# A change to a kernel

A Trainium2 kernel in Tile. Each change is traced through the code before it is run; then its result is given, and at the end why.

## The inputs

From the reference program:

~~~python
D_MODEL = 1024
BATCH = 1
SEQ = 512
DEPTH = 1
MOBA_HEADS = 8
MOBA_HEAD_DIM = 64
MOBA_BLOCK = 256
MOBA_TOPK = 3
MOBA_Q_CHUNK = 16
RET_HEADS = 8
RET_QK_DIM = 64
RET_V_DIM = 128
RET_CHUNK = 128
D_FF = 4 * D_MODEL
ROPE_THETA = 10000.0
EPS = 1e-6
MOBA_W = MOBA_HEADS * MOBA_HEAD_DIM
RET_QK_W = RET_HEADS * RET_QK_DIM
RET_V_W = RET_HEADS * RET_V_DIM
IN_SPLITS = (MOBA_W, MOBA_W, MOBA_W, RET_QK_W, RET_QK_W, RET_V_W, RET_V_W, D_MODEL, D_MODEL)
IN_WIDTH = 3 * MOBA_W + 2 * RET_QK_W + 2 * RET_V_W + 2 * D_MODEL
N_ADA = 6
kernel_name = "hybrid_moba_retention_adaln_block"
_drawn_inputs = setup_inputs
def setup_inputs(seed: int = 0) -> dict:
    key = jax.random.key(seed)
    ks = jax.random.split(key, 16)
    f32 = jnp.float32
    def nrm(k, shape, fan_in):
        return jax.random.normal(k, shape, f32) * (fan_in ** -0.5)
    return {
        "x": jax.random.normal(ks[0], (BATCH, SEQ, D_MODEL), f32),
        "c": jax.random.normal(ks[1], (BATCH, D_MODEL), f32),
        "ln1_w": 1.0 + 0.02 * jax.random.normal(ks[2], (DEPTH, D_MODEL), f32),
        "ln2_w": 1.0 + 0.02 * jax.random.normal(ks[3], (DEPTH, D_MODEL), f32),
        "w_ada": nrm(ks[4], (DEPTH, D_MODEL, N_ADA * D_MODEL), D_MODEL),
        "b_ada": 0.02 * jax.random.normal(ks[5], (DEPTH, N_ADA * D_MODEL), f32),
        "w_in": nrm(ks[6], (DEPTH, D_MODEL, IN_WIDTH), D_MODEL),
        "ret_gn_w": 1.0 + 0.02 * jax.random.normal(ks[7], (DEPTH, RET_V_W), f32),
        "w_moba_o": nrm(ks[8], (DEPTH, MOBA_W, D_MODEL), MOBA_W),
        "w_ret_o": nrm(ks[9], (DEPTH, RET_V_W, D_MODEL), RET_V_W),
        "w_out": nrm(ks[10], (DEPTH, D_MODEL, D_MODEL), D_MODEL),
        "w_ff1": nrm(ks[11], (DEPTH, D_MODEL, D_FF), D_MODEL),
        "w_ff2": nrm(ks[12], (DEPTH, D_FF, D_MODEL), D_FF),
        "final_norm_w": 1.0 + 0.02 * jax.random.normal(ks[13], (D_MODEL,), f32),
    }
def setup_inputs(seed=0):
    import zlib
    import numpy as np
    out = dict(_drawn_inputs(seed))
    spreads = {}
    factors = {'ln1_w': 5.173, 'ln2_w': 13.841, 'ret_gn_w': 21.781, 'final_norm_w': 7.516}
    for name, (base, spread) in spreads.items():
        noise = np.random.default_rng([zlib.crc32(name.encode()), seed]).standard_normal(out[name].shape)
        drawn = base * np.exp(spread * noise) if base else spread * noise
        out[name] = __import__('jax').numpy.asarray(drawn.astype(out[name].dtype))
    for name, factor in factors.items():
        out[name] = (out[name] * factor).astype(out[name].dtype)
    return out
~~~

## The kernel

This version passes the check below. Parts that the changes do not touch are left out, as marked.

~~~python
from collections import deque
from contextlib import ExitStack, nullcontext
import concourse.bass as bass
import concourse.tile as tile
from concourse import bass_utils, mybir
from concourse._compat import with_exitstack
F32 = mybir.dt.float32
F32R = mybir.dt.float32r
AF = mybir.ActivationFunctionType
ALU = mybir.AluOpType
AX = mybir.AxisListType
P = 128
D = 1024
S = 512
NT = S // P
NK = D // P
DFF = 4096
HD = 64
EPS = 1e-6
MQ, MK, MV, RQ, RK, RV, RG, GA, GR = 0, 512, 1024, 1536, 2048, 2560, 3584, 4608, 5632
@with_exitstack
def block_kernel(
# ... lines 23 to 29 left out
    b_ada: bass.AP,
    w_in: bass.AP,
    ret_gn_w: bass.AP,
    w_moba_o: bass.AP,
    w_ret_o: bass.AP,
    w_out: bass.AP,
    w_ff1: bass.AP,
    w_ff2: bass.AP,
    final_norm_w: bass.AP,
    k_rope: bass.AP,
    k_decay: bass.AP,
    k_cap: bass.AP,
    k_ident: bass.AP,
    out: bass.AP,
):
    nc = tc.nc
    w_ada, w_in, w_moba_o, w_ret_o, w_out, w_ff1, w_ff2 = (
        w[0] for w in (w_ada, w_in, w_moba_o, w_ret_o, w_out, w_ff1, w_ff2)
    )
    xs, outs = x[0], out[0]
    ACT, DVE, POOL, PE = nc.scalar, nc.vector, nc.gpsimd, nc.tensor
    dma = nc.sync.dma_start
    def pool(name, side="left"):
        stack = ExitStack()
        p = stack.enter_context(tc.tile_pool(name=name, bufs=1, side=side, reuse_waits="tile"))
        return stack, p
    psum = ctx.enter_context(tc.tile_pool(name="psum", bufs=1, space=bass.MemoryType.PSUM))
    def ps(tag):
        return psum.tile([P, 512], F32, name=f"ps_{tag}", tag=tag, bufs={"acc": 4, "S": 2, "PT": 1, "O": 1}[tag])
    g_stack, G = pool("G")
    ctx.enter_context(g_stack)
    h_stack, H = pool("H")
    hh = [H.tile([P, S], F32R, name=f"hh{j}", tag=f"hh{j}") for j in range(NK)]
    hl = [H.tile([P, S], F32R, name=f"hl{j}", tag=f"hl{j}") for j in range(NK)]
    z_stack, Z = pool("Z", "right")
    vm_stack, VM = pool("VM", "right")
    st_stack, ST = pool("start")
    ident = G.tile([P, P], F32, name="ident")
    dma(ident, k_ident)
    crow = ST.tile([8, P], F32, name="crow")
    dma(crow, c[0].rearrange("(a b) -> a b", b=P))
    params = ST.tile([72, P], F32, name="params")
    cap = G.tile([P, P], F32, name="cap")
    def load_params():
        for row, src in ((0, ln1_w), (8, ln2_w), (16, ret_gn_w), (24, b_ada)):
            n = src.shape[1] // P
            dma(params[row : row + n, :], src[0].rearrange("(a b) -> a b", b=P))
        dma(cap, k_cap)
    ones = G.tile([P, P], F32R, name="ones")
    ones32 = ST.tile([P, P], F32, name="ones32")
    POOL.memset(ones32, 1.0)
    DVE.tensor_copy(ones, ones32)
    mhalf = G.tile([P, 1], F32, name="mhalf")
    POOL.memset(mhalf, -0.5)
    epsc = G.tile([P, 1], F32, name="epsc")
    POOL.memset(epsc, EPS)
    c_ps = ps("O")
    PE.transpose(c_ps[:, :8], crow, ident[:8, :8])
    ccol = ST.tile([P, 8], F32, name="ccol")
    DVE.tensor_copy(ccol, c_ps[:, :8])
    csig = ST.tile([P, 8], F32, name="csig")
    ACT.activation(csig, ccol, AF.Sigmoid)
    cact = G.tile([P, 8], F32, name="cact")
    DVE.tensor_mul(cact, ccol, csig)
    cols = G.tile([P, 72], F32, name="cols")
    cols1 = G.tile([P, 72], F32, name="cols1")
    def param_columns():
        cols_ps = ps("O")
        PE.transpose(cols_ps[:, :72], params, ident[:72, :72])
        DVE.tensor_copy(cols, cols_ps[:, :72])
        DVE.tensor_scalar_add(cols1, cols, 1.0)
    def ln1c(j):
        return cols[:, j : j + 1]
    def ln2c(j):
        return cols[:, 8 + j : 9 + j]
    def gnc(j):
        return cols[:, 16 + j : 17 + j]
    def badac(i, j, plus1=False):
        return (cols1 if plus1 else cols)[:, 24 + 8 * i + j : 25 + 8 * i + j]
    pieces = [0]
    def load_raw(parts, width=1024):
        raw = G.tile([P, 1024], F32, name="raw", tag="raw", bufs=3)
        for view, src in parts:
            dma(view(raw), src)
        return raw
    def load_w(parts, width=1024, lo_engine=None, pool=G):
        raw = load_raw(parts)
        hi = pool.tile([P, 1024], F32R, name="whi", tag="whi", bufs=4 if pool is G else 2)
        lo = pool.tile([P, 1024], F32R, name="wlo", tag="wlo", bufs=4 if pool is G else 2)
        ACT.activation(hi[:, :width], raw[:, :width], AF.Copy)
        pieces[0] += 1
        eng = lo_engine or POOL
        eng.tensor_sub(lo[:, :width], raw[:, :width], hi[:, :width].bitcast(F32))
        return hi, lo
    def v3(t, n):
        return t.rearrange("p (k n) -> p k n", n=n)
    def rows(w, k0, nk, c0, n):
        return w[k0 * P : (k0 + nk) * P, c0 : c0 + n].rearrange("(k p) n -> p k n", p=P)
    def load_256(w, k0, c0):
        hi, lo = load_w([(lambda t: v3(t, 256), rows(w, k0, 4, c0, 256))])
        return v3(hi, 256), v3(lo, 256)
    def load_pair(w, k0, ca, cb):
        hi, lo = load_w(
            [
                (lambda t: v3(t, 256)[:, :, 0:P], rows(w, k0, 4, ca, P)),
                (lambda t: v3(t, 256)[:, :, P:256], rows(w, k0, 4, cb, P)),
            ]
        )
        return v3(hi, 256), v3(lo, 256)
    def load_512(w, k0, c0):
        hi, lo = load_w([(lambda t: v3(t, 512), rows(w, k0, 2, c0, 512))])
        return v3(hi, 512), v3(lo, 512)
    def mm3(o, lh, ll, rh, rl, first, last):
        PE.matmul(o, lh, rh, start=first, stop=False)
        PE.matmul(o, lh, rl, start=False, stop=False)
        PE.matmul(o, ll, rh, start=False, stop=last)
    def split(src, hi, lo, eh, el):
        if eh is ACT:
            ACT.activation(hi, src, AF.Copy)
        else:
            eh.tensor_copy(hi, src)
        return el.tensor_sub(lo, src, hi.bitcast(F32)).ins
    def token_rstd(work, ss, t, tag):
        r = work.tile([P, 2], F32, name="rstd", tag=tag, bufs=4)
        POOL.tensor_scalar(r[:, 0:1], ss, 1.0 / D, EPS, op0=ALU.mult, op1=ALU.add)
        POOL.tensor_tensor(r[:, 1:2], r[:, 0:1], mhalf, op=ALU.pow)
        return r[:, 1:2]
    def ada_cols(hi, lo, n0, dst):
        PE.matmul(dst, hi[:, n0 : n0 + P], ones[:, 0:2], start=True, stop=False)
        PE.matmul(dst, lo[:, n0 : n0 + P], ones[:, 0:2], start=False, stop=True)
    acc_mv = [ps("acc") for _ in range(NT)]
    acc_q0, acc_k0 = ps("S"), ps("S")
    wada_v = w_ada.rearrange("(k p) (i n) -> p k i n", p=P, n=D)
    def load_ada(j, parts=((0, 8),)):
        t = ST.tile([P, 8, 2, P], F32, name="wada", tag="wada", bufs=3)
        for k0, k1 in parts:
            for i in range(2):
                dma(t[:, k0:k1, i, :], wada_v[:, k0:k1, i, j * P : (j + 1) * P])
        return t
    xt = [ST.tile([P, D], F32, name=f"x{t}") for t in range(NT)]
    wada0 = load_ada(0)
    for t in range(NT):
        dma(xt[t], xs[t * P : (t + 1) * P, :])
        if t == 0:
            load_params()
    param_columns()
    for t in range(NT):
        sq = ST.tile([P, D], F32, name="sq", tag="sq", bufs=1)
        ss = ST.tile([P, 1], F32, name="ss", tag="ss", bufs=4)
# ... lines 179 to 181 left out
    def shift_scale(j, wa):
        acc = ST.tile([P, 256], F32, name="adaacc", tag="adaacc", bufs=2)
        wav = wa.rearrange("p k a n -> p k (a n)")
        DVE.tensor_scalar(acc, wav[:, 0, :], cact[:, 0:1], None, op0=ALU.mult)
        for k in range(1, 8):
            DVE.scalar_tensor_tensor(acc, wav[:, k, :], cact[:, k : k + 1], acc, op0=ALU.mult, op1=ALU.add)
        ahi = ST.tile([P, 256], F32R, name="adahi", tag="adahi", bufs=2)
        alo = ST.tile([P, 256], F32R, name="adalo", tag="adalo", bufs=2)
        split(acc, ahi, alo, ACT, DVE)
        cp = ps("O")
        ada_cols(ahi, alo, 0, cp[:, 0:2])
        ada_cols(ahi, alo, P, cp[:, 2:4])
        return cp
    def load_first(j):
        return load_w(
            [
                (lambda t: t[:, 0:512], w_in[j * P : (j + 1) * P, MV : MV + 512]),
                (lambda t: t[:, 512:640], w_in[j * P : (j + 1) * P, MQ : MQ + P]),
                (lambda t: t[:, 640:768], w_in[j * P : (j + 1) * P, MK : MK + P]),
            ],
            768,
            POOL,
        )
    def h_tile(j, cp):
        mod = ST.tile([P, 2], F32, name="mod", tag="mod", bufs=3)
        DVE.tensor_scalar(mod[:, 0:1], cp[:, 0:1], badac(0, j), None, op0=ALU.add)
        DVE.tensor_scalar(mod[:, 1:2], cp[:, 2:3], badac(1, j, True), ln1c(j), op0=ALU.add, op1=ALU.mult)
        tp = ps("PT")
        for t in range(NT):
            PE.transpose(tp[:, t * P : (t + 1) * P], xt[t][:, j * P : (j + 1) * P], ident)
        h32 = ST.tile([P, S], F32, name="h32", tag="h32", bufs=2)
        ACT.activation(h32, tp, AF.Identity, bias=mod[:, 0:1], scale=mod[:, 1:2])
        split(h32, hh[j], hl[j], ACT, DVE)
    w = load_first(0)
    ada = [wada0, load_ada(1)]
    cps = [shift_scale(0, ada[0])]
    ada.append(load_ada(2))
    cps.append(shift_scale(1, ada[1]))
    h_tile(0, cps[0])
    for j in range(NK):
        hi, lo = w
        if j + 3 < NK:
            ada.append(load_ada(j + 3))
        if j + 1 < NK:
            w = load_first(j + 1)
        if j + 2 < NK:
            cps.append(shift_scale(j + 2, ada[j + 2]))
        if j + 1 < NK:
            h_tile(j + 1, cps[j + 1])
        for t in range(NT):
            ts = slice(t * P, (t + 1) * P)
            mm3(acc_mv[t], hh[j][:, ts], hl[j][:, ts], hi[:, 0:512], lo[:, 0:512], j == 0, j == NK - 1)
        for a, c0 in ((acc_q0, 512), (acc_k0, 640)):
            mm3(a, hi[:, c0 : c0 + P], lo[:, c0 : c0 + P], hh[j], hl[j], j == 0, j == NK - 1)
    st_stack.close()
    a1_stack, A1 = pool("A1")
    def tmp32(name):
        tag, bufs = {
            "sw": ("rt", 2), "roped": ("rt", 2), "tmp": ("hd", 1), "osq": ("hd", 1), "sig": ("sig", 2),
        }.get(name, ("sig", 2))
        return A1.tile([P, S], F32, name=name, tag=tag, bufs=bufs)
    def proj_chunks(accs, ws, nk, bh, bl):
        for g, (hi, lo) in enumerate(ws):
            for i in range(2):
                if not accs[i:]:
                    accs.append(ps("acc"))
                cs = slice(i * P, (i + 1) * P)
                for k4 in range(4):
                    k = 4 * g + k4
                    mm3(accs[i], hi[:, k4, cs], lo[:, k4, cs], bh[k], bl[k], k == 0, k == nk - 1)
                yield
    def proj_256(w, c0, nk, bh, bl):
        accs = []
        for _ in proj_chunks(accs, [load_256(w, k0, c0) for k0 in range(0, nk, 4)], nk, bh, bl):
            pass
        return accs
    queue = deque()
    def fill(n):
        while n and queue:
            for task in list(queue)[:2]:
                if task not in primed:
                    primed.append(task)
                    next(task)
            if next(queue[0], "done") == "done":
                queue.popleft()
            else:
                n -= 1
    primed = []
    def project_256(w, c0, nk, bh, bl, end):
        ws = [load_256(w, k0, c0) for k0 in range(0, nk, 4)]
        yield
        accs, n = [], 0
        for _ in proj_chunks(accs, ws, nk, bh, bl):
            n += 1
            if n == nk // 2:
                end(accs)
            yield
    def project_pair(i):
        c0, c1 = (MQ, MK) if i < 4 else (RQ, RK)
        j = i % 4
        ws = [load_pair(w_in, k0, c0 + j * P, c1 + j * P) for k0 in (0, 4)]
        yield
        pair[i] = []
        yield from proj_chunks(pair[i], ws, NK, hh, hl)
    pair = {0: (acc_q0, acc_k0)}
    def rope(a, tab):
        sw, t = tmp32("sw"), tmp32("roped")
        for q0, q1 in ((0, 32), (32, 0), (64, 96), (96, 64)):
            ACT.activation(sw[q0 : q0 + 32, :], a[q1 : q1 + 32, :], AF.Copy)
        DVE.tensor_mul(t, a, tab[:, 0, :])
        POOL.tensor_mul(sw, sw, tab[:, 1, :])
        DVE.tensor_add(t, t, sw)
        return t
    def stack_q(t):
        q = A1.tile([P, 2, S], F32R, name="qs", tag="qs", bufs=2)
        for s in range(2):
            own, other = slice(64 * s, 64 * s + 64), slice(64 - 64 * s, 128 - 64 * s)
            DVE.tensor_copy(q[own, s, :], t[own, :])
            DVE.tensor_sub(q[other, s, :], t[own, :], q[own, s, :].bitcast(F32))
        return q
    def stack_k(t):
        kh = A1.tile([P, 2, S], F32R, name="kh", tag="kh", bufs=2)
        kl = A1.tile([P, S], F32R, name="kl", tag="kl", bufs=2)
        for s in range(2):
            own, other = slice(64 * s, 64 * s + 64), slice(64 - 64 * s, 128 - 64 * s)
            DVE.tensor_copy(kh[own, s, :], t[own, :])
            DVE.tensor_copy(kh[other, s, :], t[own, :])
            DVE.tensor_sub(kl[own, :], t[own, :], kh[own, s, :].bitcast(F32))
        return kh, kl
    def rope_table(i):
        tab = A1.tile([P, 2, S], F32, name="rope", tag="rope", bufs=1)
        dma(tab, k_rope[i].rearrange("a p s -> p a s"))
        return tab
    vm = []
    for t in range(NT):
        v = VM.tile([P, 8, P], F32R, name=f"vm{t}")
        src = acc_mv[t].rearrange("p (h d) -> p h d", d=HD)
        ACT.activation(v[:, :, 0:HD], src, AF.Copy)
        DVE.tensor_sub(v[:, :, HD:P], src, v[:, :, 0:HD].bitcast(F32))
        vm.append(v)
    ah, al = [None] * 4, [None] * 4
    qk = [None] * 8
    tabs = {}
    def rotate_q(i):
        qk[i] = [stack_q(rope(pair[i][0], tabs[i // 4]))]
    def rotate_k(i):
        qk[i] += stack_k(rope(pair[i][1], tabs[i // 4]))
        if i == 3:
            tabs[1] = rope_table(1)
    tabs[0] = rope_table(0)
    probs = [[None] * NT for _ in range(8)]
    def moba_scores(h, t):
        q, kh, kl = qk[h // 2]
        s, pb = h % 2, 64 * (h % 2)
        own = slice(pb, pb + 64)
        n = (t + 1) * P
        ts = slice(t * P, n)
        sc = ps("S")
        PE.matmul(sc[:, :n], q[:, s, ts], kh[:, s, :n], start=True, stop=False)
        PE.matmul(sc[:, :n], q[own, s, ts], kl[own, :n], start=False, stop=True)
        pr = A1.tile([P, S], F32, name="pr", tag="pr", bufs=4)
        st = A1.tile([P, 8], F32, name="stat", tag="stat", bufs=6)
        DVE.tensor_tensor(sc[:, ts], sc[:, ts], cap, op=ALU.min)
        if t >= 2:
            ACT.activation(pr[:, 0:256], sc[:, 0:256], AF.Copy, scale=1.0 / 256, accum_out=st[:, 0:1])
            DVE.tensor_scalar(st[:, 1:2], st[:, 0:1], 0.0, 0.0, op0=ALU.mult, op1=ALU.is_equal)
            DVE.tensor_scalar(st[:, 2:3], st[:, 1:2], -0.5, 2e38, op0=ALU.add, op1=ALU.mult)
            DVE.tensor_scalar(st[:, 3:4], st[:, 2:3], 3.4, None, op0=ALU.mult)
            DVE.tensor_scalar(sc[:, 0:256], sc[:, 0:256], st[:, 3:4], None, op0=ALU.min)
        DVE.tensor_reduce(st[:, 4:5], sc[:, :n], axis=AX.X, op=ALU.max)
        DVE.tensor_scalar(st[:, 5:6], st[:, 4:5], -0.125, None, op0=ALU.mult)
        ACT.activation(pr[:, :n], sc[:, :n], AF.Exp, bias=st[:, 5:6], scale=0.125, accum_out=st[:, 6:7])
        DVE.reciprocal(st[:, 7:8], st[:, 6:7])
        DVE.tensor_scalar(pr[:, :n], pr[:, :n], st[:, 7:8], None, op0=ALU.mult)
        probs[h][t] = pr
    def split_tiles(src, n, el):
        th = A1.tile([P, S], F32R, name="th", tag="th", bufs=2)
        tl = A1.tile([P, S], F32R, name="tl", tag="tl", bufs=2)
        last = split(src[:, :n], th[:, :n], tl[:, :n], ACT, el)
        return th, tl, last
    def moba_turn(h, kt):
        pt = ps("PT")
        for t in range(kt, NT):
            PE.transpose(pt[:, (t - kt) * P : (t - kt + 1) * P], probs[h][t][:, kt * P : (kt + 1) * P], ident)
        return split_tiles(pt, S - kt * P, DVE)
    attns = {}
    def moba_values(h, kt, o, th, tl):
        n = S - kt * P
        PE.matmul(o[:, kt * P :], vm[kt][:, h, :], th[:, :n], start=kt == 0, stop=False)
        PE.matmul(o[:, kt * P :], vm[kt][:, h, :], tl[:, :n], start=False, stop=kt == NT - 1)
        if kt < NT - 1:
            return
        p, s = divmod(h, 2)
        if s == 0:
            attns[p] = A1.tile([P, S], F32, name="attn", tag="attn_var", bufs=1)
        tmp = tmp32("tmp")
        ACT.activation(tmp[0:HD, :], o[64:128, :], AF.Copy)
        DVE.tensor_add(attns[p][64 * s : 64 * s + 64, :], o[0:64, :], tmp[0:HD, :])
        if s == 1:
            ah[p] = Z.tile([P, S], F32R, name=f"ah{p}", tag=f"a{p}")
            al[p] = Z.tile([P, S], F32R, name=f"al{p}", tag=f"a{p + 4}")
            split(attns[p], ah[p], al[p], DVE, POOL)
    vs = {}
    def ret_values(p):
        ws = [load_256(w_in, k0, RV + p * 256) for k0 in (0, 4)]
        yield
        vs[p] = []
        for t in range(NT):
            if t % 2 == 0:
                a = ps("acc")
            ts = slice(t * P, (t + 1) * P)
            for k in range(NK):
                hi, lo = (ws[k // 4][z][:, k % 4, :] for z in range(2))
                mm3(a[:, t % 2 * 256 : t % 2 * 256 + 256], hh[k][:, ts], hl[k][:, ts], hi, lo, k == 0, k == NK - 1)
            if t % 2:
                src = a.rearrange("p (t e) -> p t e", e=P)
                mu = A1.tile([P, 4], F32, name="mu", tag="mu", bufs=2)
                DVE.tensor_reduce(mu, src, axis=AX.X, op=ALU.add)
                DVE.tensor_scalar(mu, mu, -1.0 / P, None, op0=ALU.mult)
                v32 = tmp32("v32")
                v3d = v32.rearrange("p (t e) -> p t e", e=P)
                DVE.tensor_add(v3d, src, mu.rearrange("p (h o) -> p h o", o=1).to_broadcast([P, 4, P]))
                vh = Z.tile([P, S], F32R, name="vh", tag="v", bufs=8)
                vl = Z.tile([P, S], F32R, name="vl", tag="v", bufs=8)
                split(v32, vh, vl, ACT, POOL)
                vs[p].append((vh, vl))
            yield
    eh = A1.tile([P, 224], F32R, name="eh")
    es = A1.tile([P, 4], F32R, name="es")
    e32 = tmp32("e32")
    POOL.memset(e32, 0.0)
    POOL.memset(e32[:, 96:97], 1.0)
    for i in range(4):
        POOL.memset(e32[32 * i : 32 * i + 1, 256 + i : 257 + i], 1.0)
    DVE.tensor_copy(es, e32[:, 256:260])
    DVE.tensor_copy(eh, e32[:, 0:224])
    gate = [None] * 8
    def ret_gate(i2):
        def end(accs):
            for i, a in enumerate(accs):
                h = 2 * i2 + i
                gate[h] = Z.tile([P, S], F32, name=f"gate{h}", tag=f"z{h}")
                ACT.activation(gate[h], a, AF.Copy)
        return project_256(w_in, RG + i2 * 256, NK, hh, hl, end)
    def ret_silu(h):
        sig = tmp32("sig")
        ACT.activation(sig, gate[h], AF.Sigmoid)
        DVE.scalar_tensor_tensor(gate[h], gate[h], gnc(h), sig, op0=ALU.mult, op1=ALU.mult)
    def decay_table(h):
        dec = A1.tile([P, S], F32, name="dec", tag="dec", bufs=2)
        dma(dec, k_decay[h])
        return dec
    decs = {}
    def ret_scores(h, kt):
        q, kh, kl = qk[4 + h // 2]
        s, pb = h % 2, 64 * (h % 2)
        own = slice(pb, pb + 64)
        if kt == 0 and h < 7:
            decs[h + 1] = decay_table(h + 1)
        n = S - kt * P
        js = slice(kt * P, (kt + 1) * P)
        sc = ps("S")
        PE.matmul(sc[:, :n], kh[:, s, js], q[:, s, kt * P :], start=True, stop=False)
        PE.matmul(sc[:, :n], kl[own, js], q[own, s, kt * P :], start=False, stop=True)
        pr = A1.tile([P, S], F32, name="pr", tag="pr", bufs=4)
        DVE.tensor_mul(pr[:, :n], sc[:, :n], decs[h][:, :n])
        return split_tiles(pr, n, DVE)
    def ret_out(h, kt, o, th, tl):
        s, n = h % 2, S - kt * P
        vh, vl = (v[:, (kt % 2) * 256 + s * P : (kt % 2) * 256 + (s + 1) * P] for v in vs[h // 2][kt // 2])
        PE.matmul(o[:, kt * P :], vh, th[:, :n], start=kt == 0, stop=False)
        PE.matmul(o[:, kt * P :], vh, tl[:, :n], start=False, stop=False)
        PE.matmul(o[:, kt * P :], vl, th[:, :n], start=False, stop=kt == NT - 1)
        if kt < NT - 1:
            return None
        sq = tmp32("osq")
        ACT.activation(sq, o, AF.Square)
        DVE.tensor_mul(gate[h], gate[h], o)
        sh = A1.tile([P, S], F32R, name="sh", tag="pr", bufs=4)
        sl = A1.tile([P, S], F32R, name="sl", tag="pr", bufs=4)
        split(sq, sh, sl, ACT, DVE)
        return sh, sl
    def ret_variance(h, sh, sl):
        if h % 4 == 0:
            var[h // 4] = A1.tile([P, S], F32, name="var", tag="attn_var", bufs=1)
            POOL.memset(var[h // 4], 1.0)
        row = 32 * (h % 4)
        vp = ps("PT")
        pick = eh[:, 96 - row : 224 - row]
        PE.matmul(vp, pick, sh, start=True, stop=False)
        PE.matmul(vp, pick, sl, start=False, stop=True)
        ACT.activation(var[h // 4][row : row + 1, :], vp[row : row + 1, :], AF.Copy)
    var, rstd_rows = {}, {}
    zh, zl = [None] * 8, [None] * 8
    def ret_rstd(g):
        DVE.tensor_scalar(var[g], var[g], 1.0 / P, EPS, op0=ALU.mult, op1=ALU.add)
        ACT.activation(var[g], var[g], AF.Sqrt)
        DVE.reciprocal(var[g], var[g])
        rh = A1.tile([P, S], F32R, name="rh", tag="pr", bufs=4)
        rl = A1.tile([P, S], F32R, name="rl", tag="pr", bufs=4)
        split(var[g], rh, rl, ACT, DVE)
        rstd_rows[g] = rh, rl
    def ret_norm(h):
        rh, rl = rstd_rows[h // 4]
        pick = es[:, h % 4 : h % 4 + 1].to_broadcast([P, P])
        rp = ps("PT")
        PE.matmul(rp, pick, rh, start=True, stop=False)
        PE.matmul(rp, pick, rl, start=False, stop=True)
        zf = tmp32("zf")
        DVE.tensor_mul(zf, gate[h], rp)
        zh[h] = Z.tile([P, S], F32R, name=f"zh{h}", tag=f"z{h}")
        zl[h] = Z.tile([P, S], F32R, name=f"zl{h}", tag=f"a{h}")
        split(zf, zh[h], zl[h], ACT, POOL)
    mod2 = G.tile([P, 2, 8], F32, name="mod2")
    def ada_steps(work, which, eng, dst=None):
        todo = [(i, n0, k2) for i in which for n0 in range(0, D, 256) for k2 in range(4)]
        raws = []
        def load(step):
            i, n0, k2 = step
            raws.append(work.tile([P, 2, 256], F32, name="ada_raw", tag="ada_raw", bufs=2))
            dma(raws[-1], rows(w_ada, 2 * k2, 2, i * D + n0, 256))
        def finish(i, n0, hi, lo):
            cp = ps("acc")
            if dst is not None:
                PE.matmul(cp[:, 0:256], ones, hi, start=True, stop=False)
                PE.matmul(cp[:, 0:256], ones, lo, start=False, stop=True)
                DVE.tensor_add(dst[:, n0 : n0 + 256], dst[:, n0 : n0 + 256], cp[:, 0:256])
                return
            for n in range(2):
                ada_cols(hi, lo, n * P, cp[:, 2 * n : 2 * n + 2])
            for n in range(2):
                j = n0 // P + n
                col = cp[:, 2 * n : 2 * n + 1]
                if i == 3:
                    DVE.tensor_scalar(mod2[:, 0, j : j + 1], col, badac(3, j), None, op0=ALU.add)
                else:
                    DVE.tensor_scalar(mod2[:, 1, j : j + 1], col, badac(4, j, True), ln2c(j), op0=ALU.add, op1=ALU.mult)
        done = None
        for step in todo[:2]:
            load(step)
        after = yield
        for s_, (i, n0, k2) in enumerate(todo):
            raw = raws[s_]
            if k2 == 0:
                acc = work.tile([P, 256], F32, name="ada_acc", tag="ada_acc", bufs=1)
            with tc.issue_after(after) if after is not None else nullcontext():
                if k2 == 0:
                    eng.tensor_scalar(acc, raw[:, 0, :], cact[:, 0:1], None, op0=ALU.mult)
                else:
                    eng.scalar_tensor_tensor(
                        acc, raw[:, 0, :], cact[:, 2 * k2 : 2 * k2 + 1], acc, op0=ALU.mult, op1=ALU.add
                    )
                eng.scalar_tensor_tensor(
                    acc, raw[:, 1, :], cact[:, 2 * k2 + 1 : 2 * k2 + 2], acc, op0=ALU.mult, op1=ALU.add
                )
            if s_ + 2 < len(todo):
                load(todo[s_ + 2])
            if done:
                finish(*done)
                done = None
            if k2 == 3:
                hi = work.tile([P, 256], F32R, name="ada_hi", tag="ada_hi", bufs=1)
                lo = work.tile([P, 256], F32R, name="ada_lo", tag="ada_lo", bufs=1)
                split(acc, hi, lo, ACT, DVE)
                done = (i, n0, hi, lo)
            after = yield
        finish(*done)
    def advance(steps, after=None):
        try:
            steps.send(after)
        except StopIteration:
            pass
    def drain(steps):
        for _ in steps:
            pass
    ma, sgr = [None] * 8, [None] * 8
    def moba_out(i2):
        sig = []
        def gates(accs):
            for a in accs:
                sig.append(tmp32("sig"))
                ACT.activation(sig[-1], a, AF.Sigmoid)
        def outs_(accs):
            for i, a in enumerate(accs):
                ma[2 * i2 + i] = MA.tile([P, S], F32, name=f"ma{2 * i2 + i}")
                DVE.tensor_mul(ma[2 * i2 + i], sig[i], a)
        return (
            project_256(w_in, GA + i2 * 256, NK, hh, hl, gates),
            project_256(w_moba_o, i2 * 256, 4, ah, al, outs_),
        )
    def ret_sig(i2):
        def end(accs):
            for i, a in enumerate(accs):
                sgr[2 * i2 + i] = Z.tile([P, S], F32, name="sgr", tag="v", bufs=8)
                ACT.activation(sgr[2 * i2 + i], a, AF.Sigmoid)
        return project_256(w_in, GR + i2 * 256, NK, hh, hl, end)
    queue += [
        project_pair(1), ret_gate(0), project_pair(2), ret_gate(1), project_pair(3), ret_gate(2),
        project_pair(4), ret_values(0), ret_gate(3),
    ]
    rotate_q(0)
    rotate_k(0)
    for t in (3, 2, 1, 0):
        moba_scores(0, t)
        fill(1)
    for h in range(8):
        o = ps("O")
        for kt in range(NT):
            th, tl, _ = moba_turn(h, kt)
            if h < 7:
                moba_scores(h + 1, (3, 2, 1, 0)[kt])
            if h % 2 == 0 and kt == 0:
                rotate_q(h // 2 + 1)
            elif h % 2 == 0 and kt == 2:
                rotate_k(h // 2 + 1)
            fill(1)
            moba_values(h, kt, o, th, tl)
    vm_stack.close()
    ma_stack, MA = pool("MA", "right")
    queue += [project_pair(5), ret_values(1), *moba_out(0), *moba_out(1)]
    queue += [project_pair(6), ret_values(2), *moba_out(2), *moba_out(3)]
    queue += [project_pair(7), ret_values(3), *(ret_sig(i2) for i2 in range(4))]
    decs[0] = decay_table(0)
    background = ada_steps(A1, (3, 4), DVE)
    next(background)
    steps = [(h, kt) for h in range(8) for kt in range(NT)]
    ahead = ret_scores(0, 0)
    squares = None
    for i, (h, kt) in enumerate(steps):
        if kt == 0:
            o = ps("O")
            ret_silu(h)
        th, tl, _ = ahead
        if i + 1 < len(steps):
            ahead = ret_scores(*steps[i + 1])
        if squares is not None and kt == 0:
            ret_variance(h - 1, *squares)
        if h % 2 == 0 and kt == 3 and h < 6:
            rotate_q(5 + h // 2)
        elif h % 2 == 1 and kt == 1 and h < 6:
            rotate_k(5 + h // 2)
        if h == 4 and kt == 1:
            ret_rstd(0)
        if h == 5:
            ret_norm(kt)
        fill((3 if kt % 2 else 2) if h < 4 else 1)
        squares = ret_out(h, kt, o, th, tl)
        advance(background)
    ret_variance(7, *squares)
    fill(2)
    ret_rstd(1)
    fill(3)
    for h in range(4, 8):
        ret_norm(h)
        fill(1)
    fill(100)
    drain(background)
    a1_stack.close()
    m_stack, M = pool("M")
    g1 = M.tile([P, D], F32, name="g1")
    dma(g1, b_ada[0:1, 2 * D : 3 * D].to_broadcast([P, D]))
    mh = [M.tile([P, S], F32R, name=f"mh{j}") for j in range(NK)]
    ml = [M.tile([P, S], F32R, name=f"ml{j}") for j in range(NK)]
    a2_stack, A2 = pool("A2")
    merged = []
    def merge(i2):
        for i, a in enumerate(proj_256(w_ret_o, i2 * 256, NK, zh, zl)):
            k = 2 * i2 + i
            DVE.tensor_mul(sgr[k], sgr[k], a)
            m32 = A2.tile([P, S], F32, name="m32", tag="m32", bufs=2)
            DVE.tensor_add(m32, ma[k], sgr[k])
            merged.append(ACT.activation(mh[k], m32, AF.Copy).ins)
            DVE.tensor_sub(ml[k], m32, mh[k].bitcast(F32))
            advance(background)
            advance(background)
    wo0 = [ps("S"), ps("S"), ps("PT"), ps("O")]
    background = ada_steps(A2, (2,), DVE, g1)
    next(background)
    merge(0)
    for i2 in range(4):
        if i2 < 3:
            merge(i2 + 1)
        hi, lo = load_512(w_out, 2 * i2, 0)
        for k in (2 * i2, 2 * i2 + 1):
# ... lines 666 to 674 left out
    for t in range(NT):
        x2.append(B.tile([P, D], F32, name=f"x2_{t}"))
        dma(x2[t], xs[t * P : (t + 1) * P, :])
    g2 = B.tile([P, D], F32, name="g2")
    fw = B.tile([P, D], F32, name="fw")
# ... lines 680 to 682 left out
    h2h = H2.tile([P, NK, S], F32R, name="h2h")
    h2l = H2.tile([P, NK, S], F32R, name="h2l")
    w2_stack, W2 = pool("W2")
    def residual(work, t, half, a, g):
        hs = slice(half * 512, (half + 1) * 512)
        u = work.tile([P, 512], F32, name="u", tag="u", bufs=4)
        DVE.tensor_mul(u, a, g[:, hs])
        DVE.tensor_add(x2[t][:, hs], x2[t][:, hs], u)
    def load_late(k):
        raw = load_raw([(lambda t: t[:, 0:512], w_out[k * P : (k + 1) * P, 512:D])])
        hi = H.tile([P, 512], F32R, name=f"woh{k}", tag=f"hh{k}")
        lo = H.tile([P, 512], F32R, name=f"wol{k}", tag=f"hl{k}")
        with tc.issue_after(merged[4 + k // 2]):
            split(raw[:, 0:512], hi, lo, ACT, POOL)
        return hi, lo
# ... lines 698 to 700 left out
    for t in range(NT):
        ts = slice(t * P, (t + 1) * P)
        a = ps("acc")
# ... lines 704 to 707 left out
        y2 = W2.tile([P, D], F32, name="y2", tag="y2", bufs=2)
        ss = W2.tile([P, 1], F32, name="ss2", tag="ss2", bufs=2)
# ... lines 710 to 712 left out
        r = W2.tile([P, 2], F32, name="rs2", tag="rs2", bufs=2)
# ... lines 714 to 716 left out
        h32 = W2.tile([P, NK, P], F32, name="h2_32", tag="h2_32", bufs=2)
        for jg in range(2):
            tp = ps("S")
# ... lines 720 to 736 left out
    act = [FF.tile([P, S], F32, name=f"act{n}") for n in range(DFF // P)]
    def ff1_part(a, ws, i, cs):
        for k in range(NK):
            hi, lo = (ws[k // 4][z][:, k % 4, i * P : (i + 1) * P] for z in range(2))
            mm3(a[:, cs], hi, lo, h2h[:, k, cs], h2l[:, k, cs], k == 0, k == NK - 1)
    def ff1_end(a, n):
        r = FF.tile([P, S], F32, name="relu", tag="relu", bufs=2)
        ACT.activation(r, a, AF.Relu)
        POOL.tensor_mul(act[n], r, r)
    background = ada_steps(FF, (5,), DVE, g2)
# ... lines 747 to 749 left out
        accs = [ps("acc") for _ in range(2)]
# ... lines 751 to 768 left out
    yo = [[ps("acc") for _ in range(NT)], [ps("S"), ps("S"), ps("PT"), ps("O")]]
    nf = DFF // P
    LAST = 4
    def ff2_step(t, k, w, a, last=False):
        ts = slice(t * P, (t + 1) * P)
        (whi, wlo), (fh, fl) = w, a
        for half in range(2):
            hs = slice(half * 512, (half + 1) * 512)
            mm3(yo[half][t], fh[:, ts], fl[:, ts], whi[:, hs], wlo[:, hs], k == 0, last and half == 1)
    held = []
    for k in range(nf):
        w = load_w([(lambda t: t, w_ff2[k * P : (k + 1) * P, :])], pool=F2 if k >= nf - 2 else G)
        fh = F2.tile([P, S], F32R, name="fh", tag="fh", bufs=6)
        fl = F2.tile([P, S], F32R, name="fl", tag="fl", bufs=6)
# ... lines 783 to 788 left out
    def final(t, parts):
        ts = slice(t * P, (t + 1) * P)
        ss = F2.tile([P, 4], F32, name="ss3", tag="ss3", bufs=2)
        y = F2.tile([P, D], F32, name="y3", tag="y3", bufs=2)
        for i, (c0, c1) in enumerate(parts):
            cs, own = slice(c0, c1), c1 - c0 < 512
            a = ps("acc")[:, : c1 - c0] if own else yo[c0 // 512][t]
            for k, (whi, wlo), (fh, fl) in held:
                mm3(a, fh[:, ts], fl[:, ts], whi[:, cs], wlo[:, cs], own and k == nf - LAST, k == nf - 1)
            u = F2.tile([P, 512], F32, name="u3", tag="u", bufs=4)
# ... lines 799 to 809 left out
        def scale():
            r = F2.tile([P, 2], F32, name="rs3", tag="rs3", bufs=2)
            ACT.activation(r[:, 0:1], ss[:, len(parts) - 1 : len(parts)], AF.Sqrt, bias=ss[:, 0:1], scale=1.0 / D)
            DVE.reciprocal(r[:, 1:2], r[:, 0:1])
            o0, o1 = y[:, 0:512], y[:, 512:D]
            if t == NT - 1:
                DVE.tensor_scalar(o0, o0, r[:, 1:2], None, op0=ALU.mult)
            else:
                ACT.activation(o0, o0, AF.Copy, scale=r[:, 1:2])
            dma(outs[t * P : (t + 1) * P, 0:512], o0)
            ACT.activation(o1, o1, AF.Copy, scale=r[:, 1:2])
            (ACT.dma_start if t == NT - 1 else dma)(outs[t * P : (t + 1) * P, 512:D], o1)
# ... lines 822 to 830 left out
_INS = [
# ... lines 832 to 834 left out
_OUTS = [((1, 512, 1024), "float32")]
# ... lines 836 to 843 left out
    rope = np.zeros((2, 2, 128, 512), f)
# ... lines 845 to 847 left out
        rope[i, 0] = np.concatenate([co] * 4, 0)
        rope[i, 1] = np.concatenate([-si, si, -si, si], 0)
# ... lines 850 to 856 left out
def kernel(**inputs):
# ... lines 858 to 865 left out
    for name, a in (given | _constants()).items():
        arrays[f"in_{name}_dram"] = a
        args.append(nc.dram_tensor(f"in_{name}_dram", a.shape, _mybir.dt.from_np(a.dtype), kind="ExternalInput").ap())
    for i, (shape, dtype) in enumerate(_OUTS):
        dt = _mybir.dt.from_np(_np.dtype(dtype))
        args.append(nc.dram_tensor(f"out_{i}_dram", shape, dt, kind="ExternalOutput").ap())
# ... lines 872 to 877 left out
~~~

## The check

Each version is built for the chip and then run in the instruction-level simulator with its race detector on. The run must end, and the outputs must be finite and agree with the reference within bounds. A version can fail by a data race, a semaphore race, a deadlock, NaN or inf, wrong values, a read of memory that it has not written, or a refusal by the build. The simulator fills memory that was never written with NaN and refuses most reads of bytes that still belong to an earlier tile. Tile gives a tile its slot at its first write; tiles of one tag take their slots in the order in which the code first writes them, while other ready work may be reordered; a deadlock over slots is found when the kernel is built.

## Change 1, to the kernel above

~~~diff
--- before.py
+++ after.py
@@ -53,9 +53,17 @@
         stack = ExitStack()
         p = stack.enter_context(tc.tile_pool(name=name, bufs=1, side=side, reuse_waits="tile"))
         return stack, p
-    psum = ctx.enter_context(tc.tile_pool(name="psum", bufs=1, space=bass.MemoryType.PSUM))
+    banks = {}
+    def open_psum(name, **tags):
+        stack = ExitStack()
+        banks["pool"] = stack.enter_context(
+            tc.tile_pool(name=name, bufs=1, space=bass.MemoryType.PSUM, reuse_waits="tile")
+        )
+        banks["tags"] = tags
+        return stack
     def ps(tag):
-        return psum.tile([P, 512], F32, name=f"ps_{tag}", tag=tag, bufs={"acc": 4, "S": 2, "PT": 1, "O": 1}[tag])
+        return banks["pool"].tile([P, 512], F32, name=f"ps_{tag}", tag=tag, bufs=banks["tags"][tag])
+    psum = open_psum("psum1", acc=3, S=3, PT=1, O=1)
     g_stack, G = pool("G")
     ctx.enter_context(g_stack)
     h_stack, H = pool("H")
@@ -157,7 +165,7 @@
     def ada_cols(hi, lo, n0, dst):
         PE.matmul(dst, hi[:, n0 : n0 + P], ones[:, 0:2], start=True, stop=False)
         PE.matmul(dst, lo[:, n0 : n0 + P], ones[:, 0:2], start=False, stop=True)
-    acc_mv = [ps("acc") for _ in range(NT)]
+    acc_mv = [ps("acc"), ps("acc"), ps("acc"), ps("S")]
     acc_q0, acc_k0 = ps("S"), ps("S")
     wada_v = w_ada.rearrange("(k p) (i n) -> p k i n", p=P, n=D)
     def load_ada(j, parts=((0, 8),)):
@@ -228,11 +236,11 @@
             cps.append(shift_scale(j + 2, ada[j + 2]))
         if j + 1 < NK:
             h_tile(j + 1, cps[j + 1])
+        for a, c0 in ((acc_q0, 512), (acc_k0, 640)):
+            mm3(a, hi[:, c0 : c0 + P], lo[:, c0 : c0 + P], hh[j], hl[j], j == 0, j == NK - 1)
         for t in range(NT):
             ts = slice(t * P, (t + 1) * P)
             mm3(acc_mv[t], hh[j][:, ts], hl[j][:, ts], hi[:, 0:512], lo[:, 0:512], j == 0, j == NK - 1)
-        for a, c0 in ((acc_q0, 512), (acc_k0, 640)):
-            mm3(a, hi[:, c0 : c0 + P], lo[:, c0 : c0 + P], hh[j], hl[j], j == 0, j == NK - 1)
     st_stack.close()
     a1_stack, A1 = pool("A1")
     def tmp32(name):
@@ -255,7 +263,7 @@
         for _ in proj_chunks(accs, [load_256(w, k0, c0) for k0 in range(0, nk, 4)], nk, bh, bl):
             pass
         return accs
-    queue = deque()
+    queue, primed = deque(), []
     def fill(n):
         while n and queue:
             for task in list(queue)[:2]:
@@ -266,54 +274,77 @@
                 queue.popleft()
             else:
                 n -= 1
-    primed = []
+    def project(load, nk, bh, bl, end):
+        ws = [load(k0) for k0 in range(0, nk, 4)]
+        yield
+        for i in range(2):
+            a = ps("acc")
+            cs = slice(i * P, (i + 1) * P)
+            for k in range(nk):
+                hi, lo = ws[k // 4]
+                mm3(a, hi[:, k % 4, cs], lo[:, k % 4, cs], bh[k], bl[k], k == 0, k == nk - 1)
+                if k == nk - 1:
+                    end(i, a)
+                if k % 2:
+                    yield
     def project_256(w, c0, nk, bh, bl, end):
-        ws = [load_256(w, k0, c0) for k0 in range(0, nk, 4)]
-        yield
-        accs, n = [], 0
-        for _ in proj_chunks(accs, ws, nk, bh, bl):
-            n += 1
-            if n == nk // 2:
-                end(accs)
-            yield
+        return project(lambda k0: load_256(w, k0, c0), nk, bh, bl, end)
     def project_pair(i):
         c0, c1 = (MQ, MK) if i < 4 else (RQ, RK)
         j = i % 4
-        ws = [load_pair(w_in, k0, c0 + j * P, c1 + j * P) for k0 in (0, 4)]
-        yield
-        pair[i] = []
-        yield from proj_chunks(pair[i], ws, NK, hh, hl)
-    pair = {0: (acc_q0, acc_k0)}
-    def rope(a, tab):
-        sw, t = tmp32("sw"), tmp32("roped")
-        for q0, q1 in ((0, 32), (32, 0), (64, 96), (96, 64)):
-            ACT.activation(sw[q0 : q0 + 32, :], a[q1 : q1 + 32, :], AF.Copy)
-        DVE.tensor_mul(t, a, tab[:, 0, :])
-        POOL.tensor_mul(sw, sw, tab[:, 1, :])
-        DVE.tensor_add(t, t, sw)
-        return t
-    def stack_q(t):
+        return project(
+            lambda k0: load_pair(w_in, k0, c0 + j * P, c1 + j * P), NK, hh, hl,
+            lambda part, a: (rotate_k if part else rotate_q)(i, a),
+        )
+    later, stacked = deque(), []
+    def do_later(n):
+        for _ in range(min(n, len(later))):
+            later.popleft()()
+    def rope(i, part, a, stack):
+        sw, t = (tmp32("sig"), tmp32("sig")) if i == 0 else (tmp32("sw"), tmp32("roped"))
+        blocks = ((0, 32), (32, 0), (64, 96), (96, 64))
+        def swap(bs):
+            for q0, q1 in bs:
+                ACT.activation(sw[q0 : q0 + 32, :], a[q1 : q1 + 32, :], AF.Copy)
+        def first():
+            swap(blocks[:2])
+            DVE.tensor_mul(t, a, tabs[i // 4][:, 0, :])
+        def second():
+            swap(blocks[2:])
+            (DVE if i == 0 else POOL).tensor_mul(sw, sw, tabs[i // 4][:, 1, :])
+            if (i, part) == (3, 1):
+                tabs[1] = rope_table(1)
+        later.extend((first, second, lambda: None, lambda: DVE.tensor_add(t, t, sw)))
+        stack(t)
+    def halves(s):
+        return slice(64 * s, 64 * s + 64), slice(64 - 64 * s, 128 - 64 * s)
+    def stack_q(i, t):
         q = A1.tile([P, 2, S], F32R, name="qs", tag="qs", bufs=2)
-        for s in range(2):
-            own, other = slice(64 * s, 64 * s + 64), slice(64 - 64 * s, 128 - 64 * s)
+        def part(s):
+            own, other = halves(s)
             DVE.tensor_copy(q[own, s, :], t[own, :])
             DVE.tensor_sub(q[other, s, :], t[own, :], q[own, s, :].bitcast(F32))
-        return q
-    def stack_k(t):
+        later.extend((lambda: part(0), lambda: part(1)))
+        qk[i] = [q]
+    def stack_k(i, t):
         kh = A1.tile([P, 2, S], F32R, name="kh", tag="kh", bufs=2)
         kl = A1.tile([P, S], F32R, name="kl", tag="kl", bufs=2)
-        for s in range(2):
-            own, other = slice(64 * s, 64 * s + 64), slice(64 - 64 * s, 128 - 64 * s)
+        def copies(s):
+            own, other = halves(s)
             DVE.tensor_copy(kh[own, s, :], t[own, :])
             DVE.tensor_copy(kh[other, s, :], t[own, :])
+        def rest(s):
+            own, _ = halves(s)
             DVE.tensor_sub(kl[own, :], t[own, :], kh[own, s, :].bitcast(F32))
-        return kh, kl
+        later.extend((lambda: copies(0), lambda: rest(0), lambda: copies(1), lambda: rest(1)))
+        later.append(lambda: stacked.append(i))
+        qk[i] += [kh, kl]
     def rope_table(i):
         tab = A1.tile([P, 2, S], F32, name="rope", tag="rope", bufs=1)
         dma(tab, k_rope[i].rearrange("a p s -> p a s"))
         return tab
     vm = []
-    for t in range(NT):
+    def moba_v(t):
         v = VM.tile([P, 8, P], F32R, name=f"vm{t}")
         src = acc_mv[t].rearrange("p (h d) -> p h d", d=HD)
         ACT.activation(v[:, :, 0:HD], src, AF.Copy)
@@ -322,15 +353,15 @@
     ah, al = [None] * 4, [None] * 4
     qk = [None] * 8
     tabs = {}
-    def rotate_q(i):
-        qk[i] = [stack_q(rope(pair[i][0], tabs[i // 4]))]
-    def rotate_k(i):
-        qk[i] += stack_k(rope(pair[i][1], tabs[i // 4]))
-        if i == 3:
-            tabs[1] = rope_table(1)
+    def rotate_q(i, a):
+        rope(i, 0, a, lambda t: stack_q(i, t))
+    def rotate_k(i, a):
+        rope(i, 1, a, lambda t: stack_k(i, t))
     tabs[0] = rope_table(0)
     probs = [[None] * NT for _ in range(8)]
     def moba_scores(h, t):
+        while h // 2 not in stacked:
+            do_later(1)
         q, kh, kl = qk[h // 2]
         s, pb = h % 2, 64 * (h % 2)
         own = slice(pb, pb + 64)
@@ -370,17 +401,18 @@
         PE.matmul(o[:, kt * P :], vm[kt][:, h, :], th[:, :n], start=kt == 0, stop=False)
         PE.matmul(o[:, kt * P :], vm[kt][:, h, :], tl[:, :n], start=False, stop=kt == NT - 1)
         if kt < NT - 1:
-            return
+            return None
         p, s = divmod(h, 2)
         if s == 0:
             attns[p] = A1.tile([P, S], F32, name="attn", tag="attn_var", bufs=1)
         tmp = tmp32("tmp")
         ACT.activation(tmp[0:HD, :], o[64:128, :], AF.Copy)
-        DVE.tensor_add(attns[p][64 * s : 64 * s + 64, :], o[0:64, :], tmp[0:HD, :])
+        added = DVE.tensor_add(attns[p][64 * s : 64 * s + 64, :], o[0:64, :], tmp[0:HD, :]).ins
         if s == 1:
             ah[p] = Z.tile([P, S], F32R, name=f"ah{p}", tag=f"a{p}")
             al[p] = Z.tile([P, S], F32R, name=f"al{p}", tag=f"a{p + 4}")
             split(attns[p], ah[p], al[p], DVE, POOL)
+        return added
     vs = {}
     def ret_values(p):
         ws = [load_256(w_in, k0, RV + p * 256) for k0 in (0, 4)]
@@ -393,6 +425,8 @@
             for k in range(NK):
                 hi, lo = (ws[k // 4][z][:, k % 4, :] for z in range(2))
                 mm3(a[:, t % 2 * 256 : t % 2 * 256 + 256], hh[k][:, ts], hl[k][:, ts], hi, lo, k == 0, k == NK - 1)
+                if k == 3:
+                    yield
             if t % 2:
                 src = a.rearrange("p (t e) -> p t e", e=P)
                 mu = A1.tile([P, 4], F32, name="mu", tag="mu", bufs=2)
@@ -417,11 +451,10 @@
     DVE.tensor_copy(eh, e32[:, 0:224])
     gate = [None] * 8
     def ret_gate(i2):
-        def end(accs):
-            for i, a in enumerate(accs):
-                h = 2 * i2 + i
-                gate[h] = Z.tile([P, S], F32, name=f"gate{h}", tag=f"z{h}")
-                ACT.activation(gate[h], a, AF.Copy)
+        def end(i, a):
+            h = 2 * i2 + i
+            gate[h] = Z.tile([P, S], F32, name=f"gate{h}", tag=f"z{h}")
+            ACT.activation(gate[h], a, AF.Copy)
         return project_256(w_in, RG + i2 * 256, NK, hh, hl, end)
     def ret_silu(h):
         sig = tmp32("sig")
@@ -433,6 +466,8 @@
         return dec
     decs = {}
     def ret_scores(h, kt):
+        while 4 + h // 2 not in stacked:
+            do_later(1)
         q, kh, kl = qk[4 + h // 2]
         s, pb = h % 2, 64 * (h % 2)
         own = slice(pb, pb + 64)
@@ -557,55 +592,67 @@
     ma, sgr = [None] * 8, [None] * 8
     def moba_out(i2):
         sig = []
-        def gates(accs):
-            for a in accs:
-                sig.append(tmp32("sig"))
-                ACT.activation(sig[-1], a, AF.Sigmoid)
-        def outs_(accs):
-            for i, a in enumerate(accs):
-                ma[2 * i2 + i] = MA.tile([P, S], F32, name=f"ma{2 * i2 + i}")
-                DVE.tensor_mul(ma[2 * i2 + i], sig[i], a)
+        def gates(i, a):
+            sig.append(tmp32("sig"))
+            ACT.activation(sig[i], a, AF.Sigmoid)
+        def outs_(i, a):
+            ma[2 * i2 + i] = MA.tile([P, S], F32, name=f"ma{2 * i2 + i}")
+            DVE.tensor_mul(ma[2 * i2 + i], sig[i], a)
         return (
             project_256(w_in, GA + i2 * 256, NK, hh, hl, gates),
             project_256(w_moba_o, i2 * 256, 4, ah, al, outs_),
         )
     def ret_sig(i2):
-        def end(accs):
-            for i, a in enumerate(accs):
-                sgr[2 * i2 + i] = Z.tile([P, S], F32, name="sgr", tag="v", bufs=8)
-                ACT.activation(sgr[2 * i2 + i], a, AF.Sigmoid)
+        def end(i, a):
+            sgr[2 * i2 + i] = Z.tile([P, S], F32, name="sgr", tag="v", bufs=8)
+            ACT.activation(sgr[2 * i2 + i], a, AF.Sigmoid)
         return project_256(w_in, GR + i2 * 256, NK, hh, hl, end)
     queue += [
-        project_pair(1), ret_gate(0), project_pair(2), ret_gate(1), project_pair(3), ret_gate(2),
-        project_pair(4), ret_values(0), ret_gate(3),
+        project_pair(1), ret_gate(0), ret_gate(1), project_pair(2), ret_gate(2), project_pair(3), ret_gate(3),
+        project_pair(4), ret_values(0), ret_values(1), project_pair(5),
     ]
-    rotate_q(0)
-    rotate_k(0)
+    moba_v(0)
+    rotate_q(0, acc_q0)
+    rotate_k(0, acc_k0)
+    do_later(100)
+    for t in range(1, NT):
+        moba_v(t)
+    pinned = tc.manual_schedule(engines={mybir.EngineType.PE})
+    pinned.__enter__()
+    fill(8)
     for t in (3, 2, 1, 0):
         moba_scores(0, t)
-        fill(1)
+        fill(2)
+        do_later(2)
+    fill(1)
     for h in range(8):
         o = ps("O")
         for kt in range(NT):
+            if kt == 0:
+                fill(1)
             th, tl, _ = moba_turn(h, kt)
-            if h < 7:
-                moba_scores(h + 1, (3, 2, 1, 0)[kt])
-            if h % 2 == 0 and kt == 0:
-                rotate_q(h // 2 + 1)
-            elif h % 2 == 0 and kt == 2:
-                rotate_k(h // 2 + 1)
+            for t in ((3,), (2,), (1, 0), ())[kt]:
+                if h < 7:
+                    moba_scores(h + 1, t)
             fill(1)
-            moba_values(h, kt, o, th, tl)
+            do_later(1)
+            fill(1)
+            do_later(1)
+            moba_last = moba_values(h, kt, o, th, tl)
     vm_stack.close()
     ma_stack, MA = pool("MA", "right")
-    queue += [project_pair(5), ret_values(1), *moba_out(0), *moba_out(1)]
-    queue += [project_pair(6), ret_values(2), *moba_out(2), *moba_out(3)]
-    queue += [project_pair(7), ret_values(3), *(ret_sig(i2) for i2 in range(4))]
+    mo = [t for i2 in range(4) for t in moba_out(i2)]
+    gr = [ret_sig(i2) for i2 in range(4)]
+    queue += [
+        *mo[0:4], project_pair(6), ret_values(2), *mo[4:6], project_pair(7), ret_values(3), *mo[6:8], *gr,
+    ]
     decs[0] = decay_table(0)
     background = ada_steps(A1, (3, 4), DVE)
     next(background)
+    advance(background, moba_last)
     steps = [(h, kt) for h in range(8) for kt in range(NT)]
     ahead = ret_scores(0, 0)
+    fill(2)
     squares = None
     for i, (h, kt) in enumerate(steps):
         if kt == 0:
@@ -614,28 +661,32 @@
         th, tl, _ = ahead
         if i + 1 < len(steps):
             ahead = ret_scores(*steps[i + 1])
-        if squares is not None and kt == 0:
-            ret_variance(h - 1, *squares)
-        if h % 2 == 0 and kt == 3 and h < 6:
-            rotate_q(5 + h // 2)
-        elif h % 2 == 1 and kt == 1 and h < 6:
-            rotate_k(5 + h // 2)
-        if h == 4 and kt == 1:
+        fill(1)
+        do_later(2)
+        squares = ret_out(h, kt, o, th, tl)
+        fill((2 if kt else 3) if h < 6 else 1)
+        if kt == 0 and h:
+            ret_variance(h - 1, *last)
+        if kt == 3:
+            last = squares
+        if h == 5 and kt == 2:
             ret_rstd(0)
-        if h == 5:
+        if h == 6:
             ret_norm(kt)
-        fill((3 if kt % 2 else 2) if h < 4 else 1)
-        squares = ret_out(h, kt, o, th, tl)
         advance(background)
-    ret_variance(7, *squares)
     fill(2)
+    ret_variance(7, *last)
+    fill(4)
     ret_rstd(1)
-    fill(3)
+    fill(5)
     for h in range(4, 8):
         ret_norm(h)
-        fill(1)
+        fill(2)
     fill(100)
     drain(background)
+    pinned.__exit__(None, None, None)
+    psum.close()
+    ctx.enter_context(open_psum("psum2", acc=4, S=2, PT=1, O=1))
     a1_stack.close()
     m_stack, M = pool("M")
     g1 = M.tile([P, D], F32, name="g1")
~~~

### Trace

1. Hunks in order.
 - PSUM moves to a closable pool `psum1` (acc 3, S 3, PT 1, O 1).
 - `acc_mv[3]` moves to tag S, and the q/k matmuls precede the v ones.
 - `project` replaces the chunk generators and calls `end(i, a)` per half.
 - `rope`, `stack_q` and `stack_k` push closures onto `later`; `stacked` records finished pairs.
 - The score functions spin on `stacked`.
 - `moba_values` returns an instruction, and `ret_values` gets a mid-group yield.
 - The queues are reordered, and PE is pinned by `manual_schedule`.
 - Retention steps move: variance, rstd (h=5, kt=2) and norm (h=6).
 - `psum2` (4, 2, 1, 1) opens after `psum1` closes.

2. Banks. 3+3+1+1 = 8 and 4+2+1+1 = 8; each [128,512] F32 tile is one 2 KiB bank. At the start acc holds three v accumulators, and S holds q0, k0 and `acc_mv[3]`. Each group owns its bank, so the reordered `start` flags clear nobody else's bits. In `ret_values`, t even finishes before t odd starts in the shared bank, and the new yield at k == 3 hands control only to work in other banks. The Trainium skill's PSUM page says `first_mm` clears bits, not data, so the finished half stays.

3. Pair 0. `rope` with i == 0 takes two "sig" tiles for q and two for k, with bufs=2, after `e32`. `do_later(100)` emits q's first, second, add, part 0 and part 1 before k's first. So k's `sw` follows q's last read of `sw`, and k's `t` follows q's stacking. `tabs[0]` is assigned before this. `stacked` then holds 0.

4. Can `while h // 2 not in stacked: do_later(1)` spin on an empty deque? Each pair or gate task yields 8 times, `ret_values` 8, `w_moba_o` tasks 4. The first queue is 11 × 8 = 88. Fills: 8 + 4×2 + 1 = 17, then 9 per head, reaching 26, 35, 44, 53, 62, 71, 80, 89. Pair 1 ends at 8, pair 2 at 32 (h=1), pair 3 at 48 (h=3), pair 4 at 64 (h=5), pair 5 at 88 (h=7). Needs: pair 1 at h=1, pair 2 at h=3, pair 3 at h=5, pair 4 at `ret_scores(0, 0)`. All closures are on the deque in time. In the second queue pair 6 ends at 32 (h=2) and is needed at h=3, kt=3; pair 7 ends at 60 (h=4) and is needed at h=5, kt=3. No endless spin.

5. Do deferred rope reads block acc with PE pinned? Pair 1 leaves A and B in acc; gate 0 takes C. The first `do_later(2)` emits A's `first` and `second`, A's last reads, before D's first matmul. In the second queue, pair 6's q half ends at 28 and is read in the next step's `do_later(2)`; its k half is read at h=2, kt=3, while `ret_values` moves through the other banks. These readers need only "rt" slots and a table, never a later matmul.
 `rope_table(1)` is called inside k3's `second`, after every use of table 0, and pair 4's `first` evaluates `tabs[1]` later in the FIFO.

6. qs, kh and kl have two buffers. Pair 3's q is stacked after `44`, in h=3; the slot it takes was pair 1's, last read by scores(3,·) in h=2. Pair 4 ends its q at 60, after scores(5,·) in h=4. Pair 6 is stacked from h=2, and head 1's last score is emitted at h=1, kt=2.

7. `pr`, four slots, in the MoBA loop. After `moba_turn(h, 0)` probs[h][0] is free and takes (h+1, 3); turn 1 frees one for (h+1, 2). At kt=2 scores for t=1 and t=0 are both issued, yet only probs[h][2] has been freed. (h+1, 0) must wait for turn(h, 3), later on pinned PE. Is PE held? The t=0 scores occupy one of three S banks; turn(h, 3) needs PT and th, tl, none of which depends on that `pr`. The slots come from a free pool, so the wait resolves.

8. "sig", two buffers: gates write two tiles that live until `outs_`, and a `ret_silu` between them would hold `gate[h]`, hence `o`, hence pinned PE. Cumulative fills at `ret_silu`: 2, 15, 28, 41, 54, 67, 80. Gate tiles live over 4–12, 16–24, 44–52, 72–80. Every silu falls outside; `v32` at 36, 40, 64, 68 does too. No cycle.

9. Tag "v", eight buffers: values 0 and 1 fill it. Values 2 writes at 36, in h=2, after heads 0 and 1. Values 3 writes at 64, in h=4. `sgr` starts at 84 in h=6 on slots of heads 4 and 5; the fifth comes at 100, after the loop's 96. Tag a{h}: `zl` is written from h=6, kt=0, after fill 82, while the last read of ah/al is at 80.

10. `attn_var`, one buffer: `ret_variance(4)` now runs at h=5, kt=0, and its `POOL.memset(var[h // 4], 1.0)` precedes in code `ret_rstd(0)` at h=5, kt=2, which still works on var[0]. The memset waits for that release, and the PT bank waits with it through the ACT copy. Does `ret_rstd(0)` need PT? Between the two, PE issues scores (S), projections (acc) and `ret_out` (O). PT's next user is `ret_variance(5)` at h=6. The rstd chain is DVE and ACT plus `pr` slots for rh and rl, and sh, sl of head 4 are freed by the variance matmuls themselves. Pool also makes `wlo` for the fills; since ready work may pass the memset waiting for its slot, these proceed. It closes, with some reliance on that reordering.

11. `pr` around h=6: rh, rl, sh5, sl5 fill four slots, so pr(6,1) waits for `ret_variance(5)`, issued at kt=0. Its PE predecessors, `ret_out(6, 0)` included, need th(6,0), whose `pr` came before sh5. `ret_out(6, 1)` comes after. At kt=3, `last = squares` is set before the next head's variance.

12. New operands: POOL's `tensor_mul(sw, sw, tab)` is SBUF only; the PSUM reads in `rope` are ACT and DVE. `.ins` of a DVE add feeds `issue_after` for DVE ops; the generator is already at its first yield. `proj_chunks` remains for `merge`. `psum.close()` comes after `drain(background)`.

13. Unseen: `_constants`, `final` and `kernel` are partly left out, and nothing in the change rewrites them. No certain fault was found. The riskiest new access is the memset of var[1] before var[0]'s last use; `if h == 5 and kt == 2: ret_rstd(0)`, which needs neither PT nor var[1], closes it. The remaining danger would be a slot deadlock at the build. The forecast is a pass.

Verdict before the run: it passes the check (chance of passing: 73 in 100).

### Result

The version passed the check.

## Why change 1 passed

A near version deadlocked:

~~~text
DeadlockException: Deadlock detected!
Tile zl0_3727 (needed by I-3729, InstTensorTensor from kernel.py::159) is waiting for a slot of tag 'a0' of pool 'Z' (bufs=1); all of that tag's slots are held by ah0_1280.
Tile zl1_3812 (needed by I-3814, InstTensorTensor from kernel.py::159) is waiting for a slot of tag 'a1' of pool 'Z' (bufs=1); all of that tag's slots are held by ah1_1640.
Tile ada_hi_4104 (needed by I-4106, InstActivation from kernel.py::156) is waiting for a slot of tag 'ada_hi' (without tag= or offset=, a tile's tag is its name) of pool 'A1' (bufs=1); all of that tag's slots are held by ada_hi_3946.
[cut]
~~~

From that version to this one (the hunks that bear on the fault; 7 others are left out):

~~~diff
--- before.py
+++ after.py
@@ -588,23 +610,34 @@
     queue += [
         project_pair(1), ret_gate(0), ret_gate(1), project_pair(2), ret_gate(2), project_pair(3), ret_gate(3),
-        project_pair(4), ret_values(0), ret_values(1),
+        project_pair(4), ret_values(0), ret_values(1), project_pair(5),
     ]
+    moba_v(0)
     rotate_q(0, acc_q0)
     rotate_k(0, acc_k0)
+    do_later(100)
+    for t in range(1, NT):
+        moba_v(t)
     pinned = tc.manual_schedule(engines={mybir.EngineType.PE})
     pinned.__enter__()
-    fill(6)
+    fill(8)
     for t in (3, 2, 1, 0):
         moba_scores(0, t)
         fill(2)
-    fill(2)
+        do_later(2)
+    fill(1)
     for h in range(8):
         o = ps("O")
         for kt in range(NT):
+            if kt == 0:
+                fill(1)
             th, tl, _ = moba_turn(h, kt)
-            if h < 7:
-                moba_scores(h + 1, (3, 2, 1, 0)[kt])
-            fill(2)
-            moba_values(h, kt, o, th, tl)
+            for t in ((3,), (2,), (1, 0), ())[kt]:
+                if h < 7:
+                    moba_scores(h + 1, t)
+            fill(1)
+            do_later(1)
+            fill(1)
+            do_later(1)
+            moba_last = moba_values(h, kt, o, th, tl)
     vm_stack.close()
     ma_stack, MA = pool("MA", "right")
@@ -612,10 +645,10 @@
     gr = [ret_sig(i2) for i2 in range(4)]
     queue += [
-        project_pair(5), *mo[0:4], project_pair(6), ret_values(2), *mo[4:6], project_pair(7), ret_values(3),
-        *mo[6:8], *gr,
+        *mo[0:4], project_pair(6), ret_values(2), *mo[4:6], project_pair(7), ret_values(3), *mo[6:8], *gr,
     ]
     decs[0] = decay_table(0)
     background = ada_steps(A1, (3, 4), DVE)
     next(background)
+    advance(background, moba_last)
     steps = [(h, kt) for h in range(8) for kt in range(NT)]
     ahead = ret_scores(0, 0)
@@ -630,13 +663,14 @@
             ahead = ret_scores(*steps[i + 1])
         fill(1)
+        do_later(2)
         squares = ret_out(h, kt, o, th, tl)
-        fill((3 if kt else 1) if h < 6 else 1)
+        fill((2 if kt else 3) if h < 6 else 1)
         if kt == 0 and h:
             ret_variance(h - 1, *last)
         if kt == 3:
             last = squares
-        if h == 4 and kt == 2:
+        if h == 5 and kt == 2:
             ret_rstd(0)
-        if h == 5:
+        if h == 6:
             ret_norm(kt)
         advance(background)
~~~

A slot rule in the code decides it. `zl[h]` uses `tag=f"a{h}"`, and `ah[p]` holds that one-buffer tag until the last `w_moba_o` matmul has read it. PE is pinned, so that matmul must come before `zl[h]` in code order, or at least not depend on it.

In the passing version `project_pair(5)` sits in the first queue, so `mo[6:8]` ends at count 80. The fills give 2 + 6 × 13 = 80 by the end of h=5. `if h == 6: ret_norm(kt)` first runs at 82, after every read of `ah`.

The near version had `project_pair(5)` at the head of the second queue, which moved the end of `mo[6:8]` to 88. Its fills reach 2 + 5 × 14 = 72 before h=5, and `if h == 5` issued ret_norm(0) at 74 and ret_norm(1) at 78. The message names exactly zl0 held up by ah0 and zl1 by ah1.

Why this became a cycle is likely as follows. Both "sig" slots held the `zf` tiles whose splits wait for those tags. The gates of the last `moba_out` (counts 80 and 84) then got no slot and kept their acc banks. Pinned PE could not reach the last reads of `ah`. The `ada_hi` wait is probably a consequence.

On a chip. No chip run of this version is shown, and a pass in the simulator leaves that open.

The trace in hindsight. The forecast was right. Step 9 decided it: `zl` from count 82, last `ah`/`al` read at 80; both recount correctly. Step 8 counts the "sig" slots, the other half of the likely ring, for silu and `v32`, but not for the `zf` tiles. Its list of seven silu counts omits h=7, at 88, which also lies outside 72–80. 

Step 13 named the memset of var[1] as the riskiest access, while the near version broke on `zl`, which step 9 had closed in one clause. Step 10 leaned on a guess, that ready Pool work passes the waiting memset. The pass shows no build deadlock there, and settles nothing about the ordering itself. Steps 7 and 11, on the `pr` slots, are likewise settled for the build. No step rested on left-out lines.

To carry over. When queued work is re-paced around a pinned engine, count at which fill a shared one-buffer tag's old tile is last read and at which its successor is first written, and check which other slots the waiting writer holds meanwhile.
